# A change to a kernel

A Trainium2 kernel in Tile for eight cores. Each change is traced through the code before it is run; then its result is given, and at the end why.

## The inputs

From the reference program:

~~~python
D_MODEL = 1024
BATCH = 1
SEQ = 4096
DEPTH = 1
N_META = 16
RET_HEADS = 4
RET_WIDTH = D_MODEL // 2
RET_DV = RET_WIDTH // RET_HEADS
RET_DK = RET_DV // 2
RET_QK_WIDTH = RET_HEADS * RET_DK
CHUNK = 128
ROPE_BASE = 10000.0
POOL_WINDOWS = (2, 4, 8, 16)
POOL_GROUPS = len(POOL_WINDOWS)
POOL_WIDTH = D_MODEL // 2
POOL_CH = POOL_WIDTH // POOL_GROUPS
MIX_WIDTH = RET_WIDTH + POOL_WIDTH
IN_COLS = 2 * RET_QK_WIDTH + 2 * RET_WIDTH + POOL_WIDTH
N_GROUPS = 4
EXPERTS_PER_GROUP = 8
N_EXPERTS = N_GROUPS * EXPERTS_PER_GROUP
D_EXPERT = D_MODEL // 2
TOP_K = 2
MOE_BLOCK = 128
LN_EPS = 1e-5
GN_EPS = 1e-6
ALPHA = (2 * DEPTH) ** 0.25
BETA = (8 * DEPTH) ** -0.25
kernel_name = 'hybrid_retention_pool_hmoe'
_drawn_inputs = setup_float32
def setup_float32(seed: int = 0) -> dict:
    key = jax.random.key(0)
    ks = jax.random.split(key, 22)
    def nrm(k, shape, scale):
        return jax.random.normal(k, shape, jnp.float32) * scale
    return {
        'x': nrm(ks[0], (BATCH, SEQ, D_MODEL), 1.0),
        'meta_tokens': nrm(ks[1], (N_META, D_MODEL), 1.0),
        'ln_emb_g': 1.0 + nrm(ks[2], (D_MODEL,), 0.02),
        'ln_emb_b': nrm(ks[3], (D_MODEL,), 0.02),
        'w_in': nrm(ks[4], (DEPTH, D_MODEL, IN_COLS), D_MODEL ** -0.5),
        'pool_w': nrm(ks[5], (DEPTH, POOL_GROUPS, POOL_CH, POOL_CH), POOL_CH ** -0.5),
        'pool_b': nrm(ks[6], (DEPTH, POOL_GROUPS, POOL_CH), 0.01),
        'pool_scale': 1.0 + nrm(ks[7], (DEPTH, POOL_WIDTH), 0.02),
        'w_out': nrm(ks[8], (DEPTH, MIX_WIDTH, D_MODEL), BETA * MIX_WIDTH ** -0.5),
        'ln1_g': 1.0 + nrm(ks[9], (DEPTH, D_MODEL), 0.02),
        'ln1_b': nrm(ks[10], (DEPTH, D_MODEL), 0.02),
        'router_group_w': nrm(ks[11], (DEPTH, D_MODEL, N_GROUPS), D_MODEL ** -0.5),
        'router_group_b': nrm(ks[12], (DEPTH, N_GROUPS), 0.01),
        'router_expert_w': nrm(ks[13], (DEPTH, D_MODEL, N_EXPERTS), D_MODEL ** -0.5),
        'router_expert_b': nrm(ks[14], (DEPTH, N_EXPERTS), 0.01),
        'expert_w_gate': nrm(ks[15], (DEPTH, N_EXPERTS, D_MODEL, D_EXPERT), D_MODEL ** -0.5),
        'expert_w_up': nrm(ks[16], (DEPTH, N_EXPERTS, D_MODEL, D_EXPERT), D_MODEL ** -0.5),
        'expert_w_down': nrm(ks[17], (DEPTH, N_EXPERTS, D_EXPERT, D_MODEL), BETA * D_EXPERT ** -0.5),
        'ln2_g': 1.0 + nrm(ks[18], (DEPTH, D_MODEL), 0.02),
        'ln2_b': nrm(ks[19], (DEPTH, D_MODEL), 0.02),
    }
def setup_float32(seed=0):
    import zlib
    import numpy as np
    out = dict(_drawn_inputs(seed))
    spreads = {}
    factors = {'meta_tokens': 14.487,
     'pool_b': 7.91,
     'pool_scale': 5.467,
     'router_group_b': 19.037,
     'router_expert_b': 19.616,
     'ln2_g': 8.426,
     'ln2_b': 8.266,
     'ln_emb_b': 3.491}
    for name, (base, spread) in spreads.items():
        noise = np.random.default_rng([zlib.crc32(name.encode()), seed]).standard_normal(out[name].shape)
        drawn = base * np.exp(spread * noise) if base else spread * noise
        out[name] = __import__('jax').numpy.asarray(drawn.astype(out[name].dtype))
    for name, factor in factors.items():
        out[name] = (out[name] * factor).astype(out[name].dtype)
    return out
def setup_inputs():
    return {k: jnp.asarray(v).astype(jnp.bfloat16) for k, v in setup_float32(0).items()}
~~~

## The kernel

This version passes the check below. Parts that the changes do not touch are left out, as marked.

~~~python
import contextlib
import numpy as np
import ml_dtypes
import concourse.bass as bass
import concourse.tile as tile
from concourse import mybir
from concourse.libnrt import TRN2_NUM_CORES_PER_NODE as NODE, PhysicalAddress, get_dma_mask_from_physical, logical_to_physical_core_id
F32 = mybir.dt.float32
BF = mybir.dt.bfloat16
ALU = mybir.AluOpType
AF = mybir.ActivationFunctionType
AX = mybir.AxisListType
G8 = [list(range(8))]
P = 128
D = 1024
T = 4
NE = 32
PCW = 23 + 4 + 36 + 128 + 32 + 32 + 36 + 1 + 4
CAP = 60
OVER = 128 - CAP
NB = 9
NU = 8
NM = 13
NPOOL = 8
I32 = mybir.dt.int32
SAME = all(logical_to_physical_core_id(c, 0, trn_type="TRN2") == logical_to_physical_core_id(c, 1, trn_type="TRN2") for c in range(NODE))
ALPHA = 2.0 ** 0.25
NPBF = ml_dtypes.bfloat16
def input_shard_spec():
    return {}
def _consts():
# ... lines 32 to 51 left out
    for core in range(8):
        for half in range(2):
            for pair in range(2):
                g = gam[2 * pair + half]
                for cp in range(core):
                    wst[core, half * 64:half * 64 + 64, cp, pair] = g ** (512.0 * (core - 1 - cp))
                wst[core, half * 64:half * 64 + 64, 8, pair] = g ** (512.0 * core + 128.0)
    g128 = np.zeros((8, 128, 2))
# ... lines 60 to 66 left out
    def rows(a):
        return np.broadcast_to(np.asarray(a, np.float64)[None, None, :], (8, 128, len(a)))
    mine = np.arange(8.0)[:, None] + 8.0 * np.arange(4)[None, :]
    c["percore"] = np.concatenate([
# ... lines 71 to 73 left out
        rows(np.arange(36.0)), rows(np.ones(128)), rows((np.arange(8.0) * CAP + 1024.0 * np.arange(4)[:, None]).reshape(-1)), rows(np.tile(np.arange(8.0), 4) * (OVER - CAP) + 7.0 * CAP), rows(128.0 * np.arange(36)),
# ... lines 75 to 102 left out
def load_early(k):
    nc, cp, sp = k.nc, k.cpool, k.nc.sync
    cs = _consts()
    k.dram = {n: nc.inline_tensor(v, name="c_" + n) for n, v in cs.items()}
    pid, x = k.pid, k.ins["x"]
    k.m128 = cp.tile([P, 6, 128], BF, name="m128")
# ... lines 109 to 111 left out
    k.w_in = k.big.tile([P, 8, 2048], BF, name="w_in", offset=0)
    wi = k.ins["w_in"][0].rearrange("(k p) c -> p k c", p=128)
    sp.dma_start(out=k.w_in[:, 0:2, 0:512], in_=wi[:, 0:2, 0:512])
    k.xt = [k.big.tile([P, D], BF, name=f"x{t}", offset=(64 + 2 * t) * 1024) for t in range(T)]
    for t in range(2):
        sp.dma_start(out=k.xt[t][:], in_=x[0, bass.ds(pid * 512 + t * 128, 128), :])
    k.rows = k.big.tile([16, 128], BF, name="rows", offset=93 * 1024)
    k.rows2 = k.apool.tile([8, 128], BF, name="rows2")
    sp.dma_start(out=k.rows[0:8], in_=k.ins["ln_emb_g"][:].rearrange("(k p) -> k p", p=128))
    sp.dma_start(out=k.rows[8:16], in_=k.ins["ln_emb_b"][:].rearrange("(k p) -> k p", p=128))
    k.percore = cp.tile([P, PCW], F32, name="percore")
    sp.dma_start(out=k.percore[:], in_=k.dram["percore"][bass.ds(pid * 128, 128), :])
    sp.dma_start(out=k.w_in[:, 2:8, 0:512], in_=wi[:, 2:8, 0:512])
    k.rope = [k.big.tile([P, 2, 512], BF, name=f"rope{t}", offset=(72 + 2 * t) * 1024) for t in range(T)]
    def load_rope(t):
        sp.dma_start(out=k.rope[t][:], in_=k.dram["rope"][bass.ds(pid * 512 + t * 128, 128), :].rearrange("p (a b) -> p a b", a=2))
    sp.dma_start(out=k.xt[2][:], in_=x[0, bass.ds(pid * 512 + 256, 128), :])
    load_rope(0)
    sp.dma_start(out=k.xt[3][:], in_=x[0, bass.ds(pid * 512 + 384, 128), :])
    load_rope(1)
    sp.dma_start(out=k.w_in[:, :, 512:1024], in_=wi[:, :, 512:1024])
    load_rope(2)
    load_rope(3)
    k.xa = k.big.tile([32, D], BF, name="xa", offset=81 * 1024)
    k.xb = k.big.tile([32, D], BF, name="xb", offset=83 * 1024)
    for half in range(2):
        sp.dma_start(out=k.xa[16 * half:16 * half + 16], in_=x[0, bass.ds(k.hbase, 16), :])
        sp.dma_start(out=k.xb[16 * half:16 * half + 16], in_=k.ins["meta_tokens"][:, :])
    k.rope_ext = k.big.tile([32, 2, 256], BF, name="rope_ext", offset=91 * 1024)
    sp.dma_start(out=k.rope_ext[:], in_=k.dram["rope_ext"][:, :].rearrange("p (a b) -> p a b", a=2))
    sp.dma_start(out=k.w_in[:, :, 1536:2048], in_=wi[:, :, 1536:2048])
    sp.dma_start(out=k.rows2[0:4], in_=k.ins["pool_b"][0])
    sp.dma_start(out=k.rows2[4:8], in_=k.ins["pool_scale"][0].rearrange("(k p) -> k p", p=128))
    k.band = k.ov.tile([P, 4, 3, 128], BF, name="band", offset=8 * 1024)
    sp.dma_start(out=k.band[:], in_=k.dram["band"][:, :].rearrange("p (a b c) -> p a b c", a=4, b=3))
    k.pool_w = k.ov.tile([P, 4, 128], BF, name="pool_w", offset=11 * 1024)
    sp.dma_start(out=k.pool_w[:], in_=k.ins["pool_w"][0].rearrange("g c d -> c g d"))
    sp.dma_start(out=k.w_in[:, :, 1024:1536], in_=wi[:, :, 1024:1536])
    k.w_out = k.apool.tile([P, 8, D], BF, name="w_out")
    sp.dma_start(out=k.w_out[:], in_=k.ins["w_out"][0].rearrange("(k p) c -> p k c", p=128))
    k.bc = {}
    for n in ("ln1_g", "ln1_b"):
        k.bc[n] = cp.tile([P, D], BF, name="bc_" + n)
        sp.dma_start(out=k.bc[n][:], in_=k.ins[n][0].partition_broadcast(128))
    k.rw = k.apool.tile([P, 8, 36], BF, name="rw")
    sp.dma_start(out=k.rw[:, :, 32:36], in_=k.ins["router_group_w"][0].rearrange("(k p) c -> p k c", p=128))
    sp.dma_start(out=k.rw[:, :, 0:32], in_=k.ins["router_expert_w"][0].rearrange("(k p) c -> p k c", p=128))
    k.rb = k.apool.tile([P, 36], BF, name="rb")
    sp.dma_start(out=k.rb[:, 32:36], in_=k.ins["router_group_b"][0].partition_broadcast(128))
    sp.dma_start(out=k.rb[:, 0:32], in_=k.ins["router_expert_b"][0].partition_broadcast(128))
    pc = k.percore
    k.me, k.mine, k.i36, k.onesf = pc[:, 22:23], pc[:, 23:27], pc[:, 27:63], pc[:, 63:191]
    k.own_base, k.own_over, k.i36x128, k.pidx, k.mhalf = pc[:, 191:223], pc[:, 223:255], pc[:, 255:291], pc[:, 291:292], pc[:, 292:296]
def load_expert(k, name, kb, kk, after=None):
    nc = k.nc
    t_ = k.big.tile([P, 4 * kk, 4096 // kk], BF, name=name, offset=kb * 1024)
    if after is not None:
        nc.vector.tensor_copy(t_[:, 0:4 * kk:kk, 0:8], after)
    for g in range(4):
        nc.sync.dma_start(out=t_[:, g * kk:(g + 1) * kk], in_=k.ins[name][0, bass.ds(k.pid + 8 * g, 1)].rearrange("e (k p) c -> p (e k) c", p=128))
    return t_
def rstd(k, mv_mean, mv_var, n, w, eps, scale=1.0, name="rs"):
    nc = k.nc
    rs = k.small.tile([P, 2, w], F32, name=name)
    nc.gpsimd.tensor_scalar(rs[:n, 0], mv_var, scale * scale, eps * scale * scale, ALU.mult, ALU.add)
    nc.gpsimd.tensor_tensor(rs[:n, 0], rs[:n, 0], k.mhalf[:n, 0:w], ALU.pow)
    nc.vector.scalar_tensor_tensor(rs[:n, 1], mv_mean, -1.0, rs[:n, 0], ALU.mult, ALU.mult)
    return rs[:, 0], rs[:, 1]
def stats(k, parts, n=P):
    nc = k.nc
    st = k.small.tile([P, 2, 6], F32, name="st")
    for j in range(2):
        nc.vector.bn_stats(out=st[:n, j], in_=parts[j])
    mv = k.small.tile([P, 2], F32, name="mv")
    nc.vector.bn_aggr(out=mv[:n], in_=st[:n].rearrange("p a b -> p (a b)"))
    return mv
def embed_norm(k, src, n):
    nc = k.nc
    mv = stats(k, [src[:, 0:512], src[:, 512:1024]], n)
    rs, nmr = rstd(k, mv[:n, 0:1], mv[:n, 1:2], n, 1, 1e-5)
    xn = k.work.tile([P, D], BF, name="xn")
    nc.vector.tensor_scalar(xn[:n], src, rs[:n], nmr[:n], ALU.mult, ALU.add)
    return xn
def embed_T(k, xn, n, hT, off):
    nc = k.nc
    pt = k.ptr.tile([P, 8, 128], BF, name="tr")
    for j in range(8):
        nc.tensor.transpose(pt[:, j, :n], xn[:n, j * 128:(j + 1) * 128], k.ident[:n, :n])
    for j in range(8):
        if j % 2:
            nc.vector.tensor_scalar(hT[:, j, off:off + n], pt[:, j, :n], k.cols[:, j:j + 1], k.cols[:, 8 + j:9 + j], ALU.mult, ALU.add)
        else:
            nc.scalar.activation(hT[:, j, off:off + n], pt[:, j, :n], AF.Identity, bias=k.cols[:, 8 + j:9 + j], scale=k.cols[:, j:j + 1])
def proj(k, hT, off, n, a, b):
    nc = k.nc
    ps = k.pmm.tile([P, 512], F32, name="mm")
    for j in range(8):
        nc.tensor.matmul(ps[:n, :b - a], lhsT=hT[:, j, off:off + n], rhs=k.w_in[:, j, a:b], start=(j == 0), stop=(j == 7))
    return ps
def rope(k, ps, n, nh, tab, out, i):
    nc = k.nc
    w = nh * 64
    a, b = k.ra[i % 2], k.rb_[i % 2]
    nc.vector.tensor_tensor(a[:n, :w], ps[:n, :w], tab[:, 0, :], ALU.mult)
    pv = ps[:n, :w].rearrange("p (h s d) -> p h s d", s=2, d=32)
    bv = b[:n, :w].rearrange("p (h s d) -> p h s d", s=2, d=32)
    tv = tab[:, 1, :].rearrange("p (h s d) -> p h s d", s=2, d=32)
    for s in range(2):
        nc.vector.tensor_tensor(bv[:, :, s, :], pv[:, :, 1 - s, :], tv[:, :, s, :], ALU.mult)
    nc.gpsimd.tensor_tensor(out, a[:n, :w], b[:n, :w], ALU.add)
def kv_state(k, kt, vt, n):
    nc = k.nc
    kv = k.pmm.tile([P, 512], F32, name="mm")
    for h in range(4):
        o = 64 * (h % 2)
        nc.tensor.matmul(kv[o:o + 64, (h // 2) * 128:(h // 2) * 128 + 128], lhsT=kt[:n, h * 64:h * 64 + 64], rhs=vt[:n, h * 128:h * 128 + 128], start=True, stop=True)
    return kv
def phase_a(k):
    nc, ap, cp, pc = k.nc, k.apool, k.cpool, k.percore
    def early(name, shape, kb, dt=BF):
        return k.big.tile(shape, dt, name=name, offset=int(kb * 1024))
# ... lines 233 to 237 left out
    k.ra = [early(f"ra{i}", [P, 512], 87 + i) for i in range(2)]
    k.rb_ = [early(f"rb{i}", [P, 512], 89 + i) for i in range(2)]
    def over(name, shape, kb, dt=BF):
        return k.ov.tile(shape, dt, name=name, offset=int(kb * 1024))
# ... lines 242 to 244 left out
    hT = ap.tile([P, 8, 512], BF, name="hT")
    mixT = ap.tile([P, 8, 512], BF, name="mixT")
    v = [over(f"v{t}", [P, 512], 4 + t) if t < 2 else ap.tile([P, 512], BF, name=f"v{t}") for t in range(T)]
    sg = [over(f"sg{t}", [P, 512], t) if t < 2 else ap.tile([P, 512], BF, name=f"sg{t}") for t in range(T)]
    kvg = [ap.tile([P, 2, 128], F32, name=f"kvg{t}") if t < 3 else early("kvg3", [P, 2, 128], 92, F32) for t in range(T)]
    qz = [ap.tile([P, 2, 2, 128], BF, name=f"qz{t}") for t in range(T)]
    sT = [over(f"sT{t}", [P, 4, 128], 2 + t) if t < 2 else ap.tile([P, 4, 128], BF, name=f"sT{t}") for t in range(T)]
    Rf = [ap.tile([P, 2, 128], F32, name=f"R{i}") for i in range(2)]
    Rb = [ap.tile([P, 2, 128], BF, name=f"Rb{t}") for t in range(T)]
    k.cols = ap.tile([P, 32], F32, name="cols")
    k.lg = cp.tile([P, T, 40], F32, name="lg")
# ... lines 256 to 260 left out
    def cols(a, b):
        pt = k.ptr.tile([P, 8, 128], BF, name="tr")
        nc.tensor.transpose(pt[:, 0, :b - a], (k.rows2 if a else k.rows)[:], k.ident[:b - a, :b - a])
        nc.vector.tensor_copy(k.cols[:, a:b], pt[:, 0, :b - a])
    def do_qk(t):
        rope(k, proj(k, hT, t * 128, P, 0, 512), P, 8, k.rope[t], qk[t][:], t)
    def do_v(t):
        nc.scalar.copy(v[t][:], proj(k, hT, t * 128, P, 512, 1024)[:])
    def do_kv(t):
        kv = kv_state(k, qk[t][:, 256:512], v[t], P)
        for pr in range(2):
            nc.scalar.mul(kvg[t][:, pr], kv[:, pr * 128:pr * 128 + 128], g128[pr])
        if t:
            prev = kvg[0] if t == 1 else loc[t - 2]
            for pr in range(2):
                out = locb[:, pr] if t == T - 1 else loc[t - 1][:, pr]
                nc.vector.scalar_tensor_tensor(out, prev[:, pr], g128[pr], kvg[t][:, pr], ALU.mult, ALU.add)
    cols(0, 16)
    xn0 = embed_norm(k, k.xt[0][:], P)
    xn1 = embed_norm(k, k.xt[1][:], P)
# ... lines 281 to 308 left out
    def qkT(t):
        pt = k.ptr.tile([P, 8, 128], BF, name="tr")
        for j in range(4):
            nc.tensor.transpose(pt[:, j], qk[t][:, j * 128:j * 128 + 128], k.ident)
        nc.vector.tensor_copy(kT[t][:], pt[:, 2:4])
        nc.scalar.copy(qz[t][0:64, :, 0], pt[0:64, 0:2])
        nc.vector.tensor_copy(qz[t][64:128, :, 1], pt[64:128, 0:2])
    def scores(t):
        sc = k.pmm.tile([P, 512], F32, name="mm")
        for pr in range(2):
            nc.tensor.matmul(sc[:, pr * 256:pr * 256 + 256], lhsT=kT[t][:, pr], rhs=qz[t][:, pr].rearrange("p a b -> p (a b)"), start=True, stop=True)
        nc.vector.tensor_tensor(sT[t][:], sc[:].rearrange("p (h i) -> p h i", h=4), k.causal.unsqueeze(1).broadcast_to([P, 4, 128]), ALU.mult)
    def do_u(t):
        nc.scalar.copy(u[t][:], proj(k, hT, t * 128, P, 1536, 2048)[:])
    def do_gate(t):
        nc.scalar.activation(sg[t][:], proj(k, hT, t * 128, P, 1024, 1536)[:], AF.Silu)
    def pool1(t):
        pp = k.pmm.tile([P, 512], F32, name="mm")
        for g in range(4):
            cs = slice(g * 128, g * 128 + 128)
            nc.tensor.matmul(pp[:, cs], lhsT=u[t][:, cs], rhs=k.band[:, g, 0], start=True, stop=False)
            if t == 0:
                nc.tensor.matmul(pp[:, cs], lhsT=ue[:, cs], rhs=k.band[:32, g, 2], start=False, stop=True)
            else:
                nc.tensor.matmul(pp[:, cs], lhsT=u[t - 1][96:128, cs], rhs=k.band[96:128, g, 1], start=False, stop=True)
        nc.scalar.copy(pT[t % 2][:], pp[:])
    def pool2(t):
        p2 = k.pmm.tile([P, 512], F32, name="mm")
        for g in range(4):
            cs = slice(g * 128, g * 128 + 128)
            nc.tensor.matmul(p2[:, cs], lhsT=k.pool_w[:, g], rhs=pT[t % 2][:, cs], start=True, stop=True)
        for g in range(4):
            nc.scalar.activation(mixT[:, 4 + g, t * 128:t * 128 + 128], p2[:, g * 128:g * 128 + 128], AF.Identity, bias=k.cols[:, 28 + g:29 + g], scale=k.cols[:, 24 + g:25 + g])
    kvp = kv_state(k, ke, ve, 16)
    for pr in range(2):
        nc.vector.tensor_scalar(Rf[0][:, pr], kvp[:, pr * 128:pr * 128 + 128], pc[:, 16 + pr:17 + pr], None, ALU.mult)
    def ret_out(t):
        ro = k.pmm.tile([P, 512], F32, name="mm")
        for h in range(4):
            hs = slice(h * 128, h * 128 + 128)
            nc.tensor.matmul(ro[:, hs], lhsT=sT[t][:, h], rhs=v[t][:, hs], start=True, stop=False)
            nc.tensor.matmul(ro[:, hs], lhsT=qz[t][:, h // 2, h % 2], rhs=Rb[t][:, h // 2], start=False, stop=True)
        if t < T - 1:
            a, b = Rf[t % 2], Rf[(t + 1) % 2]
            for pr in range(2):
                nc.vector.scalar_tensor_tensor(b[:, pr], a[:, pr], g128[pr], kvg[t][:, pr], ALU.mult, ALU.add)
            nc.vector.tensor_copy(Rb[t + 1][:], b[:])
        return ro
    def group_norm(t, ro):
        st = k.small.tile([P, 4, 6], F32, name="gst")
        mv = k.small.tile([P, 4, 2], F32, name="gmv")
        for h in range(4):
            nc.vector.bn_stats(out=st[:, h], in_=ro[:, h * 128:h * 128 + 128])
            nc.vector.bn_aggr(out=mv[:, h], in_=st[:, h])
        rs, nmr = rstd(k, mv[:, :, 0], mv[:, :, 1], P, 4, 1e-6, scale=ALPHA, name="grs")
        rn = k.work.tile([P, 512], BF, name="rn")
        for h in range(4):
            hs = slice(h * 128, h * 128 + 128)
            nc.scalar.activation(rn[:, hs], ro[:, hs], AF.Identity, bias=nmr[:, h:h + 1], scale=rs[:, h:h + 1])
        nc.vector.tensor_tensor(rn[:], rn[:], sg[t][:], ALU.mult)
        return rn
    def ret_T(t, rn):
        pt = k.ptr.tile([P, 8, 128], BF, name="tr")
        for h in range(4):
            nc.tensor.transpose(pt[:, h], rn[:, h * 128:h * 128 + 128], k.ident)
        nc.scalar.copy(mixT[:, 0:4, t * 128:t * 128 + 128], pt[:, 0:4])
    def out_proj(t):
        ts = slice(t * 128, t * 128 + 128)
        po = []
        for j in range(2):
            p_ = k.pmm.tile([P, 512], F32, name="mm")
            for i, kk in enumerate((4, 5, 6, 7, 0, 1, 2, 3)):
                nc.tensor.matmul(p_[:], lhsT=mixT[:, kk, ts], rhs=k.w_out[:, kk, j * 512:j * 512 + 512], start=(i == 0), stop=False)
            for kk in range(4):
                nc.tensor.matmul(p_[:, kk * 128:kk * 128 + 128], lhsT=hT[:, 4 * j + kk, ts], rhs=k.ident, start=False, stop=(kk == 3))
            po.append(p_)
        return po
    def ln1(t, po):
        h1 = cp.tile([P, D], BF, name=f"h1_{t}")
        k.h1.append(h1)
        layer_norm(k, po, h1, "ln1_g", "ln1_b", ALPHA)
    def logits(t):
        pt = k.ptr.tile([P, 8, 128], BF, name="tr")
        h1T = k.work.tile([P, 8, 128], BF, name="h1T")
        for j in range(8):
            nc.tensor.transpose(pt[:, j], k.h1[t][:, j * 128:j * 128 + 128], k.ident)
        nc.vector.tensor_copy(h1T[:, 0:4], pt[:, 0:4])
        nc.scalar.copy(h1T[:, 4:8], pt[:, 4:8])
        ps = k.pmm.tile([P, 512], F32, name="mm")
        for j in range(8):
            nc.tensor.matmul(ps[:, :36], lhsT=h1T[:, j], rhs=k.rw[:, j], start=(j == 0), stop=(j == 7))
        route_tile(k, t, ps)
    k.h1 = []
    qkT(0)
    nc.scalar.copy(ue[:], proj(k, hTe, 0, 32, 1536, 2048)[:32])
    scores(0)
    qkT(1)
    do_u(0)
    scores(1)
    qkT(2)
    do_u(1)
    scores(2)
    qkT(3)
    cols(16, 24)
    nc.vector.tensor_tensor(k.cols[:, 28:32], k.cols[:, 16:20], k.cols[:, 20:24], ALU.mult)
    nc.vector.tensor_scalar(k.cols[:, 28:32], k.cols[:, 28:32], 1.0 / ALPHA, None, ALU.mult)
    nc.vector.tensor_scalar(k.cols[:, 24:28], k.cols[:, 20:24], 1.0 / ALPHA, None, ALU.mult)
    pool1(0)
    scores(3)
    k.wu = load_expert(k, "expert_w_up", 32, 8)
    for n in ("ln2_g", "ln2_b"):
        k.bc[n] = k.cpool.tile([P, D], BF, name="bc_" + n)
        nc.sync.dma_start(out=k.bc[n][:], in_=k.ins[n][0].partition_broadcast(128))
    clear(k, 0, 8 * CAP, 120)
    pool1(1)
    pool2(0)
    do_gate(0)
    pool2(1)
    for c in range(8):
        for pr in range(2):
            nc.vector.scalar_tensor_tensor(Rf[0][:, pr], every[:, c, pr], pc[:, 2 * c + pr:2 * c + pr + 1], Rf[0][:, pr], ALU.mult, ALU.add)
    nc.vector.tensor_copy(Rb[0][:], Rf[0][:])
    do_gate(1)
    ro0 = ret_out(0)
    do_u(2)
    rn0 = group_norm(0, ro0)
    ro1 = ret_out(1)
    do_u(3)
    rn1 = group_norm(1, ro1)
    ret_T(0, rn0)
    po0 = out_proj(0)
    ret_T(1, rn1)
    ln1(0, po0)
    k.ag_h1(0)
    po1 = out_proj(1)
    do_gate(2)
    ln1(1, po1)
    logits(0)
    do_gate(3)
    logits(1)
    pool1(2)
    payload(k, 0)
    k.ag_h1(1)
    pool1(3)
    pool2(2)
    ro2 = ret_out(2)
    pool2(3)
    first = wave1(k)
    next(first)
    rn2 = group_norm(2, ro2)
    ro3 = ret_out(3)
    next(first)
    ret_T(2, rn2)
    po2 = out_proj(2)
    next(first)
    rn3 = group_norm(3, ro3)
    ln1(2, po2)
    k.ag_h1(2)
    ret_T(3, rn3)
    po3 = out_proj(3)
    logits(2)
    next(first, None)
    ln1(3, po3)
    logits(3)
    payload(k, 1)
    k.ag_h1(3)
def layer_norm(k, parts, out, g, b, scale=1.0):
    nc = k.nc
    mv = stats(k, [p[:] for p in parts])
    rs, nmr = rstd(k, mv[:, 0:1], mv[:, 1:2], P, 1, 1e-5 / (scale * scale))
    normalize(k, parts, out, g, b, rs, nmr)
def normalize(k, parts, out, g, b, rs, nmr):
    nc = k.nc
    xn = k.work.tile([P, D], BF, name="xn")
    for j in range(2):
        js = slice(j * 512, j * 512 + 512)
        nc.scalar.activation(xn[:, js], parts[j][:], AF.Identity, bias=nmr, scale=rs)
        nc.vector.tensor_tensor(xn[:, js], xn[:, js], k.bc[g][:, js], ALU.mult)
        nc.vector.tensor_tensor(out[:, js], xn[:, js], k.bc[b][:, js], ALU.add)
def route_tile(k, t, ps):
    nc, lg = k.nc, k.lg
    nc.vector.tensor_tensor(lg[:, t, 0:36], ps[:, :36], k.rb[:], ALU.add)
    gi = k.small.tile([P, 8], mybir.dt.uint32, name="gi")
    nc.vector.max_with_indices(k.gm[:, t], gi[:], lg[:, t, 32:40])
    gif = k.small.tile([P, 1], F32, name="gif")
    nc.vector.tensor_copy(gif[:], gi[:, 0:1])
    off = k.small.tile([P, 4], F32, name="goff")
    nc.vector.tensor_scalar(off[:], k.i36[:, 0:4], gif[:], -1.0e30, ALU.not_equal, ALU.mult)
    msk = k.small.tile([P, 32], F32, name="emsk")
    nc.vector.tensor_tensor(msk[:].rearrange("p (g e) -> p g e", g=4), lg[:, t, 0:32].rearrange("p (g e) -> p g e", g=4), off[:].unsqueeze(2).broadcast_to([P, 4, 8]), ALU.add)
    nc.vector.max_with_indices(k.em[:, t], k.ei[:, t], msk[:])
    nc.vector.tensor_copy(k.pay[:, t], k.ei[:, t, 0:2])
def weights(k):
    nc, mp = k.nc, k.mpool
    d = mp.tile([P, T, 4], F32, name="gd")
    nc.vector.tensor_tensor(d[:], k.lg[:, :, 32:36], k.gm[:, :, 0:1].broadcast_to([P, T, 4]), ALU.subtract)
    th = mp.tile([P, T, 4], F32, name="gth")
    nc.scalar.activation(th[:], d[:], AF.Tanh, scale=0.5)
    dd = mp.tile([P, T], F32, name="edd")
    nc.vector.tensor_tensor(dd[:], k.em[:, :, 0], k.em[:, :, 1], ALU.subtract)
    t2 = mp.tile([P, T], F32, name="et2")
    nc.scalar.activation(t2[:], dd[:], AF.Tanh, scale=0.5)
    den = mp.tile([P, T, 4], F32, name="gden")
# ... lines 512 to 514 left out
    gs = mp.tile([P, T], F32, name="gs")
    nc.vector.tensor_reduce(gs[:], th[:], AX.X, ALU.add)
    gp = mp.tile([P, T], F32, name="gp")
    nc.vector.reciprocal(gp[:], gs[:])
    k.w12 = mp.tile([P, T, 2], F32, name="w12")
# ... lines 520 to 522 left out
def payload(k, w):
    nc, cc = k.nc, k.cc
    pt = k.ptr.tile([P, 8, 128], BF, name="tr")
    nc.tensor.transpose(pt[:4, 0], k.pay[:, 2 * w:2 * w + 2].rearrange("p a b -> p (a b)"), k.ident)
    payT = k.small.tile([4, 128], BF, name="payT")
    nc.vector.tensor_copy(payT[:], pt[:4, 0])
    inc = cc.remote_dma_broadcast_einops(k.every_r[w][:], payT[:], remote_sem=cc.sems[1 + w], repeat="R p f -> S p R f")
    cc.wait_inc(cc.sems[1 + w], inc, acquire=[k.every_r[w][:]])
def members(k, w, M):
    nc = k.nc
    pt = k.ptr.tile([P, 8, 128], BF, name="tr")
    for c in range(8):
        nc.tensor.transpose(pt[:, c, 0:4], k.every_r[w][:, c], k.ident[:4, :4])
    E = k.E[w]
    nc.vector.tensor_copy(E[:].rearrange("p v (t c) -> p c t v", c=8), pt[:, :, 0:4].rearrange("p c (t v) -> p c t v", v=2))
    M2 = k.small.tile([P, 4, 16], BF, name="M2", bufs=2)
    mine = k.mine.unsqueeze(2).broadcast_to([P, 4, 16])
    nc.vector.tensor_tensor(M, E[:, 0:1].broadcast_to([P, 4, 16]), mine, ALU.is_equal)
    nc.vector.tensor_tensor(M2[:], E[:, 1:2].broadcast_to([P, 4, 16]), mine, ALU.is_equal)
    nc.vector.tensor_tensor(M, M, M2[:], ALU.add)
def any_of(k, M, n, out):
    nc = k.nc
    A2 = k.small.tile([P, 2, 32], BF, name="A2", bufs=2)
    nc.vector.tensor_tensor(A2[:, :, 0:n], M[:, 0:2], M[:, 2:4], ALU.add)
    nc.vector.tensor_tensor(out, A2[:, 0, 0:n], A2[:, 1, 0:n], ALU.add)
def wave1(k):
    nc = k.nc
    def over(name, shape, off, dt=F32):
        return k.ov.tile(shape, dt, name=name, offset=off)
# ... lines 552 to 565 left out
    nc.vector.memset(sinc[:, 0:1], 0.0)
    yield
    MAf = MA[:].rearrange("p a b -> p (a b)")
    ps = k.pmm.tile([P, 512], F32, name="mm")
# ... lines 570 to 583 left out
    for i in range(16):
        (nc.gpsimd if i >= 13 else nc.vector).tensor_scalar(lo[:, i], k.i128b, slo[:, i:i + 1], None, ALU.is_equal)
    yield
    pl = k.pmm.tile([P, 512], F32, name="mm")
    plv = pl[:, 0:8].rearrange("p (v b) -> p v b", v=2)
    for i in range(16):
        nc.tensor.matmul(plv, lhsT=lo[:, i], rhs=rhs[:, :, i], start=(i == 0), stop=(i == 15))
    nc.vector.tensor_copy(L[:], plv)
    nc.vector.scalar_tensor_tensor(tok[:], L[:, 1], 128.0, L[:, 0], ALU.mult, ALU.add)
    for g in range(4):
        xg = over(f"xg1_{g}", [P, D], 8192 + 2048 * g, BF)
        nc.gpsimd.indirect_dma_start(out=xg[:], out_offset=None, in_=k.h1all[0:2048, :], in_offset=bass.IndirectOffsetOnAxis(ap=tok[:, g:g + 1], axis=0))
        k.xg1.append(xg)
    return_rows(k, cr[:], slice(0, 16), r1, rr, rri, rhl)
    nc.vector.tensor_scalar(left[:], slo[:], 128.0, None, ALU.is_ge)
    for v in range(2):
        nc.vector.tensor_tensor(rhr[:, v], MAv, k.V[:, v, 0:16].unsqueeze(2).broadcast_to([P, 16, 4]), ALU.mult)
    yield
    pr = k.pmm.tile([P, 512], F32, name="mm")
    prv = pr[:, 0:8].rearrange("p (v b) -> p v b", v=2)
    for i in range(16):
        nc.tensor.matmul(prv, lhsT=lo[:, i], rhs=rhr[:, :, i], start=(i == 0), stop=(i == 15))
    nc.vector.tensor_copy(L2[:], prv)
    nc.vector.tensor_scalar(L2[:, 1], L2[:, 1], -1.0, None, ALU.add)
    nc.vector.scalar_tensor_tensor(ret[:], L2[:, 0], 32.0, L2[:, 1], ALU.mult, ALU.add)
def return_rows(k, rank, cols, r1, rr, rri, rhl):
    nc = k.nc
    nc.vector.tensor_scalar(r1[:], rank, float(CAP), None, ALU.is_ge)
    nc.vector.tensor_tensor(rr[:], rank, k.own_base[:, cols], ALU.add)
    nc.vector.tensor_tensor(r1[:], r1[:], k.own_over[:, cols], ALU.mult)
    nc.vector.tensor_tensor(rr[:], rr[:], r1[:], ALU.add)
    nc.vector.tensor_scalar(rri[:], rr[:], 1.0, None, ALU.add)
    nc.vector.tensor_scalar(rhl[:, 0], rri[:], 5, None, ALU.arith_shift_right)
    nc.vector.tensor_scalar(rhl[:, 1], rri[:], 31, None, ALU.bitwise_and)
    nc.vector.tensor_copy(k.V[:, :, cols], rhl[:])
def wave2(k):
    nc, mp = k.nc, k.mpool
    sinc = mp.tile([P, 129], F32, name="sinc")
    nc.vector.memset(sinc[:, 0:1], 0.0)
    MA = mp.tile([P, 5, 32], BF, name="MA")
    nc.vector.tensor_tensor(MA[:, 0:4, 0:16], k.MA1[:, 0:4], k.left[:].unsqueeze(1).broadcast_to([P, 4, 16]), ALU.mult)
    members(k, 1, MA[:, 0:4, 16:32])
    any_of(k, MA, 32, MA[:, 4])
    yield
    MAc = mp.tile([P, 4, 32], BF, name="MAc")
    MAf = MA[:].rearrange("p a b -> p (a b)")
    ps = k.pmm.tile([P, 512], F32, name="mm")
    nc.tensor.matmul(ps[:, 256:384], lhsT=k.ones, rhs=MAf[:, 0:128], start=True, stop=True)
    nc.tensor.matmul(ps[:, 0:160], lhsT=k.tri, rhs=MAf, start=True, stop=True)
    nc.vector.tensor_tensor_scan(sinc[:, 1:129], k.onesf, ps[:, 256:384], 0.0, ALU.mult, ALU.add)
    ends = sinc[:, 0:129:32]
    n4 = mp.tile([P, 4], F32, name="n4")
    nc.vector.tensor_tensor(n4[:], ends[:, 1:5], ends[:, 0:4], ALU.subtract)
    sl = mp.tile([P, 4, 32], F32, name="sl")
    nc.vector.tensor_tensor(sl[:], sinc[:, 0:128].rearrange("p (a b) -> p a b", a=4), ps[:, 0:128].rearrange("p (a b) -> p a b", a=4), ALU.add)
    rank = mp.tile([P, 16], F32, name="rank")
    nc.vector.tensor_copy(rank[:], ps[:, 144:160])
    nbi = mp.tile([P, 4], I32, name="nbi")
    nc.vector.tensor_scalar(nbi[:], n4[:], 1.0 / 128, 127.0 / 128 - 0.5 + 1.0 / 256, ALU.mult, ALU.add)
    k.nb = nb = mp.tile([P, 5], F32, name="nb")
    nc.vector.memset(nb[:, 0:1], 0.0)
    nc.vector.tensor_tensor_scan(nb[:, 1:5], k.onesf[:, 0:4], nbi[:], 0.0, ALU.mult, ALU.add)
    adj = mp.tile([P, 4], F32, name="adj")
    nc.vector.scalar_tensor_tensor(adj[:], nb[:, 0:4], 128.0, ends[:, 0:4], ALU.mult, ALU.subtract)
    nc.vector.tensor_tensor(sl[:], sl[:], adj[:].unsqueeze(2).broadcast_to([P, 4, 32]), ALU.add)
    nc.vector.tensor_tensor(sl[:], sl[:], MA[:, 0:4], ALU.mult)
    s2 = mp.tile([P, 2, 32], F32, name="s2")
    nc.vector.tensor_tensor(s2[:], sl[:, 0:2], sl[:, 2:4], ALU.add)
    nc.vector.tensor_tensor(s2[:, 0], s2[:, 0], s2[:, 1], ALU.add)
    slot = mp.tile([P, 32], F32, name="slot")
    none = mp.tile([P, 32], F32, name="none")
    nc.vector.tensor_scalar(none[:], MA[:, 4], -128.0 * 64, 128.0 * 64, ALU.mult, ALU.add)
    nc.vector.tensor_tensor(slot[:], s2[:, 0], none[:], ALU.add)
    k.slo = mp.tile([P, 32], F32, name="slo")
    shi_i = mp.tile([P, 32], I32, name="shi_i")
    nc.vector.tensor_scalar(shi_i[:], slot[:], 1.0 / 128, -63.5 / 128, ALU.mult, ALU.add)
    nc.vector.scalar_tensor_tensor(k.slo[:], shi_i[:], -128.0, slot[:], ALU.mult, ALU.add)
    k.shi = mp.tile([P, 32], F32, name="shi")
    nc.vector.tensor_tensor(k.shi[:], slot[:], k.slo[:], ALU.subtract)
    yield
    r1, rr = mp.tile([P, 16], F32, name="rr1"), mp.tile([P, 16], F32, name="rr")
    rri, rhl = mp.tile([P, 16], I32, name="rri"), mp.tile([P, 2, 16], I32, name="rhl")
    one_hots(k)
    yield
    k.tok2, k.oh2 = lists(k, 0, NB)
    for b in range(3):
        k.xg[4 + b] = gather(k, k.tok2, b)
    block_groups(k)
    yield
    return_rows(k, rank[:], slice(16, 32), r1, rr, rri, rhl)
    yield
    k.ret2 = ret_lists(k, k.oh2, 0, NB)
    k.counts = max_count(k)
    next(k.counts)
    yield
    next(k.counts, None)
    k.mxr = nc.values_load(k.mci[0:1, 0:1], engines=(mybir.EngineType.SP, mybir.EngineType.Pool), min_val=0, max_val=128, skip_runtime_bounds_check_because="computed below 129")
    with k.tc.If(k.mxr > CAP):
        clear(k, 8 * CAP, 1024, 68)
    yield
    weights(k)
    owner = owner_side(k)
    next(owner)
    yield
    next(owner, None)
def clear(k, a, b, p):
    for t in range(T):
        rows = k.sendb[t * 1024 + a:t * 1024 + b, :]
        q = 4 * (b - a) // p
        k.nc.sync.dma_start(out=rows.rearrange("(p q) (a b) -> p (q a) b", p=p, a=4), in_=k.zero[:p].unsqueeze(1).broadcast_to([p, q, 256]))
def owner_side(k):
    nc, mp = k.nc, k.mpool
    i8 = k.i36[:, 0:8]
    oi = mp.tile([P, T, 2], I32, name="oi")
    nc.vector.tensor_copy(oi[:], k.ei[:, :, 0:2])
    nc.vector.tensor_scalar(oi[:], oi[:], 7, None, ALU.bitwise_and)
    eif = mp.tile([P, T, 2], F32, name="eif")
    nc.vector.tensor_copy(eif[:], oi[:])
    O = mp.tile([P, 2, T, 8], BF, name="O")
    for j in range(2):
        nc.vector.tensor_tensor(O[:, j], eif[:, :, j:j + 1].broadcast_to([P, T, 8]), i8.unsqueeze(1).broadcast_to([P, T, 8]), ALU.is_equal)
    Os = mp.tile([P, T, 8], BF, name="Os")
    nc.vector.tensor_tensor(Os[:], O[:, 0], O[:, 1], ALU.add)
    yield
    ps = k.pmm.tile([P, 512], F32, name="mm")
    nc.tensor.matmul(ps[:, 0:32], lhsT=k.tri, rhs=Os[:].rearrange("p a b -> p (a b)"), start=True, stop=True)
    recv = mp.tile([P, 2, T], F32, name="recv")
    tm = mp.tile([P, T, 8], F32, name="rtm")
    rd = mp.tile([P, 2, T], F32, name="rrd")
# ... lines 713 to 718 left out
    ov = mp.tile([P, 2, T], F32, name="rov")
    nc.vector.tensor_scalar(ov[:], ej, float(OVER - CAP), 7.0 * CAP, ALU.mult, ALU.add)
    nc.vector.tensor_tensor(rd[:], rd[:], ov[:], ALU.mult)
    k.recv_i = mp.tile([P, 2, T], I32, name="recv_i")
    nc.vector.tensor_tensor(k.recv_i[:], recv[:], rd[:], ALU.add)
    k.dg = mp.tile([P, T, 2, 128], BF, name="dg")
    for t in range(T):
        for j in range(2):
            nc.gpsimd.tensor_scalar(k.dg[:, t, j], k.ident, k.w12[:, t, j:j + 1], 1.0 / ALPHA, ALU.mult, ALU.mult)
def block_groups(k):
    nc, mp, nb = k.nc, k.mpool, k.nb
    eg = mp.tile([P, 36], F32, name="eg")
    nc.vector.tensor_scalar(eg[:], k.i36, nb[:, 1:2], None, ALU.is_ge)
    for g in (2, 3):
        nc.vector.scalar_tensor_tensor(eg[:], k.i36, nb[:, g:g + 1], eg[:], ALU.is_ge, ALU.add)
    k.egi = mp.tile([P, 40], I32, name="egi")
    nc.vector.tensor_copy(k.egi[:, 0:36], eg[:])
    nc.vector.tensor_copy(k.egi[:, 36:37], nb[:, 4:5])
def max_count(k):
    nc, mp = k.nc, k.mpool
    i8 = k.i36[:, 0:8]
    ei = mp.tile([P, 64], I32, name="mc_i")
# ... lines 741 to 743 left out
    ef = mp.tile([P, 64], BF, name="mc_f")
    nc.vector.tensor_copy(ef[:], ei[:])
    oa = mp.tile([P, 8, 64], BF, name="oa")
    nc.vector.tensor_tensor(oa[:], ef[:].unsqueeze(1).broadcast_to([P, 8, 64]), i8.unsqueeze(2).broadcast_to([P, 8, 64]), ALU.is_equal)
    ob = mp.tile([P, 8, 32], BF, name="ob")
    nc.vector.tensor_tensor(ob[:], oa[:, :, 0:32], oa[:, :, 32:64], ALU.add)
    yield
    pc_ = k.pmm.tile([P, 512], F32, name="mm")
    nc.tensor.matmul(pc_[:, 0:256], lhsT=k.ones, rhs=ob[:].rearrange("p a b -> p (a b)"), start=True, stop=True)
    mx = mp.tile([P, 1], F32, name="mxc")
    nc.vector.tensor_reduce(mx[:], pc_[:, 0:256], AX.X, ALU.max)
    k.mci = mp.tile([P, 1], I32, name="mci")
    nc.vector.tensor_copy(k.mci[:], mx[:])
def list_of(k, oh, n, vals, name):
    nc, mp = k.nc, k.mpool
    rhs = mp.tile([P, 2, 32, n], BF, name=f"rhs_{name}{n}")
# ... lines 760 to 764 left out
    ps = k.pmm.tile([P, 512], F32, name="mm")
# ... lines 766 to 768 left out
    L = mp.tile([P, 2, n], F32, name=f"L_{name}{n}")
    nc.vector.tensor_copy(L[:], psv)
    return L
def one_hots(k):
    for i in range(32):
        (k.nc.gpsimd if i >= 32 - NPOOL else k.nc.vector).tensor_scalar(k.lo[:, i], k.i128b, k.slo[:, i:i + 1], None, ALU.is_equal)
def lists(k, b0, n):
    nc, mp = k.nc, k.mpool
    oh = mp.tile([P, 32, n], BF, name=f"oh_hi{n}")
    nc.vector.tensor_tensor(oh[:], k.shi[:].unsqueeze(2).broadcast_to([P, 32, n]), k.i36x128[:, b0:b0 + n].unsqueeze(1).broadcast_to([P, 32, n]), ALU.is_equal)
    L = list_of(k, oh, n, (None, k.ptile[:, 32:64]), "tok")
    tok = mp.tile([P, n], I32, name=f"tok{b0}")
    nc.vector.scalar_tensor_tensor(tok[:], L[:, 1], 128.0, L[:, 0], ALU.mult, ALU.add)
    return tok, oh
def ret_lists(k, oh, b0, n):
    nc, mp = k.nc, k.mpool
    L = list_of(k, oh, n, (k.V[:, 0], k.V[:, 1]), "ret")
    nc.vector.tensor_scalar(L[:, 1], L[:, 1], -1.0, None, ALU.add)
    ret = mp.tile([P, n], I32, name=f"ret{b0}")
    nc.vector.scalar_tensor_tensor(ret[:], L[:, 0], 32.0, L[:, 1], ALU.mult, ALU.add)
    return ret
def gather(k, tok, b, name="xg", bufs=3):
    nc = k.nc
    xg = k.mwork.tile([P, D], BF, name=name, bufs=bufs)
    nc.gpsimd.indirect_dma_start(out=xg[:], out_offset=None, in_=k.h1all[:, :], in_offset=bass.IndirectOffsetOnAxis(ap=tok[:, b:b + 1], axis=0))
    return xg
def run_blocks(k, blocks, xg, gathers, hooks=None):
    nc, wk = k.nc, k.mwork
    def hook():
        if hooks is not None:
            next(hooks, None)
    def xT_of(xg):
        pt = k.ptr.tile([P, 8, 128], BF, name="tr")
        for j in range(8):
            nc.tensor.transpose(pt[:, j], xg[:, j * 128:j * 128 + 128], k.ident)
        xT = wk.tile([P, 8, 128], BF, name="xT")
        nc.vector.tensor_copy(xT[:], pt[:])
        return xT
    def of(eg, n, j):
        return slice(eg * n + j, eg * n + j + 1) if isinstance(eg, int) else bass.ds(eg * n + j, 1)
    def half(xT, w, eg):
        ps = k.pmm.tile([P, 512], F32, name="mm")
        for j in range(8):
            nc.tensor.matmul(ps[:], lhsT=xT[:, j], rhs=w[:, of(eg, 8, j)], start=(j == 0), stop=(j == 7))
        return ps
    def aT_of(a):
        pt = k.ptr.tile([P, 8, 128], BF, name="tr")
        for j in range(4):
            nc.tensor.transpose(pt[:, j], a[:, j * 128:j * 128 + 128], k.ident)
        aT = wk.tile([P, 4, 128], BF, name="aT")
        nc.vector.tensor_copy(aT[:], pt[:, 0:4])
        return aT
    def down(aT, ret, eg):
        y = wk.tile([P, D], BF, name="y", bufs=3)
        for h in range(2):
            py = k.pmm.tile([P, 512], F32, name="mm")
            for j in range(4):
                nc.tensor.matmul(py[:], lhsT=aT[:, j], rhs=k.wd[:, of(eg, 4, j), h * 512:h * 512 + 512], start=(j == 0), stop=(j == 3))
            (nc.scalar.copy if h else nc.vector.tensor_copy)(y[:, h * 512:h * 512 + 512], py[:])
        nc.gpsimd.indirect_dma_start(out=k.sendb[:, :], out_offset=bass.IndirectOffsetOnAxis(ap=ret(), axis=0), in_=y[:], in_offset=None, oob_is_err=False)
    xT = xT_of(xg[0])
    prev = None
    for i, block in enumerate([*blocks, None]):
        if block is not None:
# ... lines 833 to 837 left out
            pg = half(xT, k.wg, eg)
            sl = wk.tile([P, 512], BF, name="silu")
            nc.scalar.activation(sl[:], pg[:], AF.Silu)
        if prev:
            aT = aT_of(prev[0])
        hook()
        if block is not None:
            pu = half(xT, k.wu, eg)
            act = wk.tile([P, 512], BF, name="act")
            nc.vector.tensor_tensor(act[:], sl[:], pu[:], ALU.mult)
            if i + 1 < len(blocks):
                xT = xT_of(xg[i + 1])
        if prev:
            down(aT, prev[1], prev[2])
        hook()
        if block is not None:
            prev = (act, ret, eg)
    return prev[0]
def more_blocks(k, b0):
    tok, oh = lists(k, b0, NM)
    ret = ret_lists(k, oh, b0, NM)
    xg = {0: gather(k, tok, 0), 1: gather(k, tok, 1)}
    def later(b):
        def go():
            xg[b] = gather(k, tok, b)
        return go
    run_blocks(k, [((b0 + b,), lambda b=b: ret[:, b:b + 1]) for b in range(NM)], xg, {b - 2: later(b) for b in range(2, NM)})
def moe(k):
    nc, tc = k.nc, k.tc
    k.lo = k.mpool.tile([P, 32, 128], BF, name="oh_lo")
    k.xg = xg = dict(enumerate(k.xg1))
    def later(b):
        def go():
            xg[4 + b] = gather(k, k.tok2, b, "xg_ahead", 1) if b >= NU else gather(k, k.tok2, b)
        return go
    second = [((b,), lambda b=b: k.ret2[:, b:b + 1]) for b in range(NB)]
    blocks = [(g, lambda g=g: k.ret1[:, g:g + 1]) for g in range(4)] + second[:NU]
    last = run_blocks(k, blocks, xg, {1 + b: later(b) for b in range(3, NB)}, wave2(k))
    k.done = k.mpool.tile([P, 2], F32, name="done")
    nc.vector.tensor_scalar(k.done[:], last[:, 0:2], 0.0, 1e-5 / (ALPHA * ALPHA), ALU.mult, ALU.add)
    regs = nc.values_load(k.egi[0:1, 36:37], min_val=0, max_val=36, skip_runtime_bounds_check_because="computed below 37")
    with tc.If(regs > NU):
        last = run_blocks(k, second[NU:], {b - NU: xg[4 + b] for b in range(NU, NB)}, {})
        nc.vector.tensor_scalar(k.done[:], last[:, 0:2], 0.0, 1e-5 / (ALPHA * ALPHA), ALU.mult, ALU.add)
        for b0 in range(NB, 35, NM):
            with tc.If(regs > b0):
                more_blocks(k, b0)
def finish(k, out):
    nc, tc = k.nc, k.tc
    root = k.mpool.tile([P, 1], F32, name="root")
    nc.scalar.activation(root[:], k.done[:, 1:2], AF.Sqrt)
    k.eps2 = k.done[:, 0:1]
    land = k.big.tile([P, 8, T, D], BF, name="land", offset=32 * 1024)
    ov = out.rearrange("(r t p) d -> t p r d", t=T, p=P)
    engines = [mybir.EngineType.Pool, mybir.EngineType.SP]
    with tc.collective(replica_groups=G8, shared_outs=[land[:]] + [r[:, :] for r in k.recvb], sems=2 * T + 1) as cc:
        def a2a(t, a, b, sem):
            dst, src = k.recvb[t][a:b, :], k.sendb[t * 1024 + a:t * 1024 + b, :]
            inc = cc.remote_dma_broadcast_einops(dst.flatten(), src.flatten(), remote_sem=cc.sems[sem], rearrange="R (S c) -> S (R c)")
            return dst, inc
        def results(t):
            dst, inc = a2a(t, 0, 8 * CAP, t)
            cc.wait_inc(cc.sems[t], inc, acquire=[dst])
        def send(t, o):
            for arm in tc.SwitchCoreId(engines, n=NODE if SAME else 4 * NODE):
                place = arm.node_id_4 & 1
                rank = arm.logical % 8
                phys = [logical_to_physical_core_id((arm.logical - rank + r) % NODE, place, trn_type="TRN2") for r in range(8)]
                masks = [get_dma_mask_from_physical(p, phys[0]) for p in phys]
                to = PhysicalAddress.from_phys(phys[0])
                cc.remote_dma(land[:, rank, t], o[:], remote_sem=cc.sems[T + t], pid=to.pnc, routing_id=to.rid, dma_engine_mask=masks[rank])
                if rank == 0:
                    cc.wait_inc(cc.sems[T + t], sum(bin(m).count("1") for m in masks), acquire=[land[:, :, t]])
                    nc.sync.dma_start(out=ov[t], in_=land[:, :, t])
        with tc.If(k.mxr > CAP):
            sent = [a2a(t, 8 * CAP, 1024, 2 * T) for t in range(T)]
            cc.wait_inc(cc.sems[2 * T], sum(i for _, i in sent), acquire=[d for d, _ in sent])
        with tc.manual_schedule(engines={mybir.EngineType.Pool}):
# ... lines 916 to 924 left out
            for t in range(T):
                o = k.mwork.tile([P, D], BF, name="o")
                combine(k, t, ys[t], o)
                send(t, o)
def gather_results(k, t):
    nc = k.nc
    ys = []
    for j in range(2):
        yg = k.big.tile([P, D], BF, name=f"yg{t}{j}", offset=(4 * t + 2 * j) * 1024)
        nc.gpsimd.indirect_dma_start(out=yg[:], out_offset=None, in_=k.recvb[t][:, :], in_offset=bass.IndirectOffsetOnAxis(ap=k.recv_i[:, j, t:t + 1], axis=0))
        ys.append(yg)
    return ys
def combine(k, t, ys, o):
    nc, wk = k.nc, k.mwork
    po = []
    for h in range(2):
        hs = slice(h * 512, h * 512 + 512)
        p_ = k.pmm.tile([P, 512], F32, name="mm")
# ... lines 943 to 947 left out
    rs = k.small.tile([P, 3], F32, name="rs2")
# ... lines 949 to 952 left out
def kernel(tc, ins, outs):
# ... lines 954 to 958 left out
    k.h1all = nc.dram_tensor("h1all", [4096, D], BF)
    k.sendb = nc.dram_tensor("sendb", [T * 1024, D], BF)
    k.recvb = [nc.dram_tensor(f"recvb{t}", [1024, D], BF) for t in range(T)]
    def ag_h1(t):
        dst = k.h1all[t * 1024:t * 1024 + 1024, :].rearrange("(r p) d -> p r d", p=P)
        sem = k.cc.sems[3 + t // 2]
        k.h1_inc += k.cc.remote_dma_broadcast_einops(dst, k.h1[t][:], remote_sem=sem, repeat="R p d -> S p R d", exact_deps=True)
        if t % 2:
            k.cc.wait_inc(sem, k.h1_inc, acquire=[k.h1all[(t - 1) * 1024:(t + 1) * 1024, :]])
            k.h1_inc = 0
    k.h1_inc = 0
    k.xg1 = []
    k.ag_h1 = ag_h1
    with (
        tc.sbuf_pool(name="const", bufs=1) as k.cpool,
# ... lines 974 to 979 left out
    ):
        k.every_st = k.cpool.tile([P, 8, 2, 128], BF, name="every_st")
        k.every_r = [k.cpool.tile([4, 8, 128], BF, name=f"every_r{w}") for w in range(2)]
        k.E = [k.cpool.tile([P, 2, 16], BF, name=f"E{w}") for w in range(2)]
        k.V = k.cpool.tile([P, 2, 32], BF, name="V")
        k.zero = k.cpool.tile([P, 256], BF, name="zero")
        k.gm = k.cpool.tile([P, T, 8], F32, name="gm")
        k.em = k.cpool.tile([P, T, 8], F32, name="em")
        k.ei = k.cpool.tile([P, T, 8], mybir.dt.uint32, name="ei")
        k.pay = k.cpool.tile([P, T, 2], BF, name="pay")
        with contextlib.ExitStack() as st:
            k.cc = st.enter_context(tc.collective(replica_groups=G8, shared_outs=[k.every_st[:], k.every_r[0][:], k.every_r[1][:], k.h1all[:, :]], sems=5))
            with tc.sbuf_pool(name="work", bufs=2) as k.work, tc.sbuf_pool(name="apool", bufs=1) as k.apool:
                load_early(k)
                phase_a(k)
# ... lines 995 to 1000 left out
~~~

## The check

Each version is built for the chip and then run in the instruction-level simulator with its race detector on. The run must end, and the outputs must be finite and agree with the reference within bounds. A version can fail by a data race, a semaphore race, a deadlock, NaN or inf, wrong values, a read of memory that it has not written, or a refusal by the build. The simulator fills memory that was never written with NaN and refuses most reads of bytes that still belong to an earlier tile. Tile gives a tile its slot at its first write; tiles of one tag take their slots in the order in which the code first writes them, while other ready work may be reordered; a deadlock over slots is found when the kernel is built. The race detector takes semaphore waits and drains, with what follows from them, as order. Queue order serves between TensorE's matmuls and transposes, except in the row-tile case below; on another engine it does not order a compute instruction's write after an earlier compute instruction's read, whatever the distance. It also counts as data races, when nothing orders them, two engines on one PSUM bank and 32-partition quadrant, reads included; two matmuls from different row tiles of one tiling mode into one bank and quadrant; and two Pool instructions in which different Q7 cores both read or both write the same 16 partitions, the cores being counted from each operand's start partition. A wait on an engine's compute instruction covers its earlier compute instructions. Most reads of SBUF or PSUM bytes last written under another tensor's name are refused, padding included.

## Change 1, to the kernel above

~~~diff
--- before.py
+++ after.py
@@ -153,10 +153,10 @@
     for n in ("ln1_g", "ln1_b"):
         k.bc[n] = cp.tile([P, D], BF, name="bc_" + n)
         sp.dma_start(out=k.bc[n][:], in_=k.ins[n][0].partition_broadcast(128))
-    k.rw = k.apool.tile([P, 8, 36], BF, name="rw")
+    k.rw = cp.tile([P, 8, 36], BF, name="rw")
     sp.dma_start(out=k.rw[:, :, 32:36], in_=k.ins["router_group_w"][0].rearrange("(k p) c -> p k c", p=128))
     sp.dma_start(out=k.rw[:, :, 0:32], in_=k.ins["router_expert_w"][0].rearrange("(k p) c -> p k c", p=128))
-    k.rb = k.apool.tile([P, 36], BF, name="rb")
+    k.rb = cp.tile([P, 36], BF, name="rb")
     sp.dma_start(out=k.rb[:, 32:36], in_=k.ins["router_group_b"][0].partition_broadcast(128))
     sp.dma_start(out=k.rb[:, 0:32], in_=k.ins["router_expert_b"][0].partition_broadcast(128))
     pc = k.percore
@@ -403,75 +403,81 @@
     nc.scalar.copy(ue[:], proj(k, hTe, 0, 32, 1536, 2048)[:32])
     scores(0)
     qkT(1)
-    do_u(0)
     scores(1)
     qkT(2)
-    do_u(1)
     scores(2)
     qkT(3)
-    cols(16, 24)
-    nc.vector.tensor_tensor(k.cols[:, 28:32], k.cols[:, 16:20], k.cols[:, 20:24], ALU.mult)
-    nc.vector.tensor_scalar(k.cols[:, 28:32], k.cols[:, 28:32], 1.0 / ALPHA, None, ALU.mult)
-    nc.vector.tensor_scalar(k.cols[:, 24:28], k.cols[:, 20:24], 1.0 / ALPHA, None, ALU.mult)
-    pool1(0)
+    do_u(0)
     scores(3)
     k.wu = load_expert(k, "expert_w_up", 32, 8)
     for n in ("ln2_g", "ln2_b"):
         k.bc[n] = k.cpool.tile([P, D], BF, name="bc_" + n)
         nc.sync.dma_start(out=k.bc[n][:], in_=k.ins[n][0].partition_broadcast(128))
     clear(k, 0, 8 * CAP, 120)
-    pool1(1)
-    pool2(0)
-    do_gate(0)
-    pool2(1)
     for c in range(8):
         for pr in range(2):
             nc.vector.scalar_tensor_tensor(Rf[0][:, pr], every[:, c, pr], pc[:, 2 * c + pr:2 * c + pr + 1], Rf[0][:, pr], ALU.mult, ALU.add)
     nc.vector.tensor_copy(Rb[0][:], Rf[0][:])
-    do_gate(1)
+    do_gate(0)
+    cols(16, 24)
+    nc.vector.tensor_tensor(k.cols[:, 28:32], k.cols[:, 16:20], k.cols[:, 20:24], ALU.mult)
+    nc.vector.tensor_scalar(k.cols[:, 28:32], k.cols[:, 28:32], 1.0 / ALPHA, None, ALU.mult)
+    nc.vector.tensor_scalar(k.cols[:, 24:28], k.cols[:, 20:24], 1.0 / ALPHA, None, ALU.mult)
     ro0 = ret_out(0)
-    do_u(2)
+    pool1(0)
     rn0 = group_norm(0, ro0)
     ro1 = ret_out(1)
-    do_u(3)
+    do_u(1)
+    pool2(0)
     rn1 = group_norm(1, ro1)
+    do_gate(1)
     ret_T(0, rn0)
     po0 = out_proj(0)
-    ret_T(1, rn1)
     ln1(0, po0)
     k.ag_h1(0)
+    pool1(1)
+    ret_T(1, rn1)
+    pool2(1)
     po1 = out_proj(1)
+    ln1(1, po1)
+    do_u(2)
+    logits(0)
+    do_u(3)
     do_gate(2)
-    ln1(1, po1)
-    logits(0)
-    do_gate(3)
     logits(1)
-    pool1(2)
     payload(k, 0)
     k.ag_h1(1)
+    do_gate(3)
+    ro2 = ret_out(2)
+    pool1(2)
+    rn2 = group_norm(2, ro2)
+    ro3 = ret_out(3)
     pool1(3)
-    pool2(2)
-    ro2 = ret_out(2)
-    pool2(3)
     first = wave1(k)
     next(first)
-    rn2 = group_norm(2, ro2)
-    ro3 = ret_out(3)
+    pool2(2)
+    pool2(3)
+    rn3 = group_norm(3, ro3)
     next(first)
     ret_T(2, rn2)
     po2 = out_proj(2)
     next(first)
-    rn3 = group_norm(3, ro3)
     ln1(2, po2)
     k.ag_h1(2)
     ret_T(3, rn3)
     po3 = out_proj(3)
-    logits(2)
-    next(first, None)
     ln1(3, po3)
-    logits(3)
-    payload(k, 1)
-    k.ag_h1(3)
+    def rest():
+        logits(2)
+        next(first, None)
+        yield
+        logits(3)
+        payload(k, 1)
+        k.ag_h1(3)
+        yield
+        yield
+        yield from wave2(k)
+    k.rest = rest()
 def layer_norm(k, parts, out, g, b, scale=1.0):
     nc = k.nc
     mv = stats(k, [p[:] for p in parts])
@@ -625,7 +631,6 @@
     members(k, 1, MA[:, 0:4, 16:32])
     any_of(k, MA, 32, MA[:, 4])
     yield
-    MAc = mp.tile([P, 4, 32], BF, name="MAc")
     MAf = MA[:].rearrange("p a b -> p (a b)")
     ps = k.pmm.tile([P, 512], F32, name="mm")
     nc.tensor.matmul(ps[:, 256:384], lhsT=k.ones, rhs=MAf[:, 0:128], start=True, stop=True)
@@ -660,7 +665,6 @@
     nc.vector.scalar_tensor_tensor(k.slo[:], shi_i[:], -128.0, slot[:], ALU.mult, ALU.add)
     k.shi = mp.tile([P, 32], F32, name="shi")
     nc.vector.tensor_tensor(k.shi[:], slot[:], k.slo[:], ALU.subtract)
-    yield
     r1, rr = mp.tile([P, 16], F32, name="rr1"), mp.tile([P, 16], F32, name="rr")
     rri, rhl = mp.tile([P, 16], I32, name="rri"), mp.tile([P, 2, 16], I32, name="rhl")
     one_hots(k)
@@ -872,7 +876,7 @@
         return go
     second = [((b,), lambda b=b: k.ret2[:, b:b + 1]) for b in range(NB)]
     blocks = [(g, lambda g=g: k.ret1[:, g:g + 1]) for g in range(4)] + second[:NU]
-    last = run_blocks(k, blocks, xg, {1 + b: later(b) for b in range(3, NB)}, wave2(k))
+    last = run_blocks(k, blocks, xg, {1 + b: later(b) for b in range(3, NB)}, k.rest)
     k.done = k.mpool.tile([P, 2], F32, name="done")
     nc.vector.tensor_scalar(k.done[:], last[:, 0:2], 0.0, 1e-5 / (ALPHA * ALPHA), ALU.mult, ALU.add)
     regs = nc.values_load(k.egi[0:1, 36:37], min_val=0, max_val=36, skip_runtime_bounds_check_because="computed below 37")
~~~

### Trace

1. Hunks in order.
 - `k.rw` and `k.rb` move from `k.apool` to `cp`: 8·36·2 = 576 bytes and 72 bytes per partition.
 - The phase_a schedule is rewritten. do_u, do_gate, pool1, pool2 and cols(16, 24) change places, touching `u`, `sg`, `pT`, `mixT`, `k.cols` and PSUM tags "mm" and "tr".
 - logits(2), the end of wave1, logits(3), payload(k, 1) and ag_h1(3) go into a generator `rest()`, which ends with `yield from wave2(k)`.
 - `MAc` (4·32·2 = 256 bytes) leaves wave2.
 - One `yield` leaves wave2, just before `r1, rr`.
 - moe passes `k.rest` as the hooks in place of `wave2(k)`.

2. Deferred routing: does the new home of `rw` and `rb` outlive its readers? logits reads `k.rw[:, j]` and route_tile reads `k.rb[:]`. The const pool also holds `k.h1[t]`, `k.lg`, `k.em` and `k.pay`, and its `with` opens outside the one of apool. The DMAs in load_early still write both tiles under the new handles, columns 32:36 and 0:32, which is all 36. Growth is 648 bytes in const before padding. Closed by `k.rw = cp.tile(...)`.

3. Does `k.work` survive into the hooks? logits does `h1T = k.work.tile(...)`, while the printed `with` for work covers load_early and phase_a. Lines 995 to 1000 are left out, and so are most lines of combine, so what `k.work` names later cannot be read. The question stays open and carries no verdict.

4. Hook counting. run_blocks calls hook() twice per step, and 12 blocks plus the None step give 13 steps, so 26 calls.
 - Call 1 runs logits(2) and the last wave1 segment, which writes `ret[:]`. The first `down` is at i = 1, after call 3, so its index list exists.
 - Call 2 runs logits(3), payload(k, 1) and ag_h1(3). Call 3 is empty.
 - Call 4 runs `members(k, 1, ...)` and `any_of`. Call 5 runs through one_hots. Call 6 runs lists and the gathers `k.xg[4 + b]` for b = 0..2.
 - `xT_of(xg[4])` comes at i = 3, after call 7. Call 6 is earlier.
 - Call 8 writes `k.ret2`; second-wave block 0 is scattered at i = 5, after call 11.
 The remaining wave2 segments fit in the 26 calls.

5. Do the waits move with the deferred block? ag_h1(2) is still in phase_a and adds to `k.h1_inc`. ag_h1(3) adds and then waits on `cc.sems[4]` with both increments, then zeroes the count. payload(k, 1) waits on `cc.sems[2]`. The sum is intact, and the acquire covers `k.h1all[2048:4096]`, which the wave2 gathers read after call 2.

6. Pool path by tile.
 - pool1(0) reads `u[0]` and `ue`: do_u(0) and the copy into `ue` precede it.
 - pool1(1) reads `u[1]` and `u[0]`: do_u(1) precedes.
 - pool1(2) and pool1(3) read `u[1..3]`: do_u(2) and do_u(3) precede.
 - `pT[0]` goes pool1(0), pool2(0), pool1(2), pool2(2); `pT[1]` goes pool1(1), pool2(1), pool1(3), pool2(3). No overwrite precedes its reader.
 - pool2 reads `k.cols[:, 24:32]`, written right after cols(16, 24), before ret_out(0).
 - `mixT[:, 4:8]` for t is written before out_proj(t) for all four t.

7. Retention path. Rb[0] is written after the loop over `every`, before ret_out(0). ret_out(0) writes Rb[1], read by ret_out(1); ret_out(2) follows and uses Rb[2] from ret_out(1). ret_out(3) comes after ret_out(2). Order holds.

8. Gate path, tile by tile. group_norm(t, ro) ends with `nc.vector.tensor_tensor(rn[:], rn[:], sg[t][:], ALU.mult)`. The only printed writer of `sg[t]` is do_gate: `nc.scalar.activation(sg[t][:], proj(...)[:], AF.Silu)`. Calls in the new order:
 - t = 0: do_gate(0) after the Rb[0] copy, group_norm(0) after pool1(0). Write first.
 - t = 1: `ro1 = ret_out(1)`, do_u(1), pool2(0), `rn1 = group_norm(1, ro1)`, then `do_gate(1)`. Read first.
 - t = 2: do_gate(2) before logits(1), group_norm(2) after pool1(2). Write first.
 - t = 3: do_gate(3) before ret_out(2), group_norm(3) after pool2(3). Write first.

9. Is there another writer of `sg[1]` before that read? The old list had do_gate(1) right after the Rb[0] copy; the diff removes that call, and the only other one added is below group_norm(1). `sg[1]` is `over("sg1", [P, 512], 1)`, bytes 1024 to 2047 of the ov pool. The printed ov neighbours sit elsewhere: sg0 at 0, sT0 and sT1 at 2 and 3 KiB, v0 and v1 at 4 and 5 KiB, band at 8 KiB. The left-out lines 281 to 308 sit among the projections; none is shown to write it, and the passing version kept this call in the printed list.

10. Can the scheduler put the write first? Dependencies follow the traced order. The multiply is traced before the activation, so the pair is recorded as a write after a read, and the activation has to wait for the multiply. No reordering moves the Silu ahead of its reader. The VectorE multiply for t = 1 therefore reads 512 bf16 per partition under the name sg1 with nothing written under that name. The bytes are either never written or the remains of something else; both are refused. If it went on, the bytes would reach ret_T(1), out_proj(1) and h1 of tile 1.

11. Remaining place: wave1's first segment now precedes pool2(2) and pool2(3). Its offsets are in the left-out lines 552 to 565, and `pool_w` lies at 11 to 12 KiB; the printed xg1 tiles (8 to 16 KiB) are written in a later segment, after pool2(3). Nothing printed collides.

12. Weighing. The read of `sg[1]` ahead of do_gate(1) holds on every schedule and comes in the first half of the phase. The open points of steps 3 and 11 are only possible and come later. The likeliest first report is a read of unwritten memory in group_norm(1); a build-time complaint about the slot of a tile read before its first write is a lesser possibility.

Verdict before the run: it reads memory that it has not written, or goes out of bounds (chance of passing: 4 in 100).

### Result

The version read memory that it had not written, or went out of bounds.

~~~text
concourse.bass_interp.WorkerFailure: Worker process crashed during simulation: 1 (exit code 1), 5 (exit code 1), 7 (exit code 1)
Worker 1 raised RuntimeError: Attempt to read data for sbuf tensor sg1_227 (id: 72) accessed memory that's uninitialized
(The other workers' errors are in this exception's `raised`, and on stderr.)
~~~

## Trying a fix

Step 8 found this fault. The message's sbuf tensor `sg1_227` is `sg[1]`, read uninitialized by the multiply in `group_norm(1, ro1)` because the change put `do_gate(1)` on the line below it. A repair has to write the gate first; the other three tiles already do.

~~~diff
--- before.py
+++ after.py
@@ -430,6 +430,6 @@
     do_u(1)
     pool2(0)
+    do_gate(1)
     rn1 = group_norm(1, ro1)
-    do_gate(1)
     ret_T(0, rn0)
     po0 = out_proj(0)
~~~

With the swap, the Silu writes all 512 columns of `sg[1]` before the multiply is traced, so the read gets a real dependency on it. One more "mm" tile is taken while `ro1` is live, but its activation frees it without waiting for `ro1`. Two faults could still be hidden: a placed tile of wave1's first segment over something `pool2(2)` or `pool2(3)` reads, and `k.work` in the deferred `logits`. Both rest on left-out lines. Chance of passing: 82 in 100.

The patched version passed the check.

The run confirms that with `do_gate(1)` above `group_norm(1, ro1)` the whole version passes, though not on a chip. The patch cures the fault: the multiply now reads what the Silu wrote. It gives up only the place of one call below group_norm(1); the rest of the new schedule and `k.rest` stay. The two hidden faults that the forecast feared in left-out lines did not show.

## Why change 1 failed

The rule is that a tile's writer must be traced before its reader, because Tile takes its dependencies from the order of the code. Before the change, `do_gate(1)` stood ahead of `ret_out(0)` and so ahead of every group_norm call. Why the build let the read through is not shown.

On a chip the multiply would scale the normalised rows of tile 1 by whatever those SBUF bytes held, and the product would reach h1 of tile 1 and its routing.

The trace in hindsight. The right cause was reached. Steps 8 and 9 decided it: only t = 1 has the read first, and no other printed line writes that tile. Step 10 rightly denied the scheduler a rescue. Step 5 words one thing wrongly: `ag_h1(3)` and `payload(k, 1)` do not themselves wait, since `cc.wait_inc` only declares the count, and this core's later accesses of the buffers in `acquire=` wait for it. Its sum of the increments and its order of the gathers stand.

The counts that hold on recounting are 576 + 72 = 648 bytes, 13 steps with 26 hook calls, and hook call 6 ahead of the transpose that follows call 7.

Steps 3 and 11 rested on left-out lines. The patched version keeps the deferred `k.rest` and the early wave1 segment and passes, so neither doubt showed as a fault in the simulator. The build complaint of step 12, held as a lesser possibility, did not come.

To carry over. When a Tile schedule written as a list of calls is reordered, pair every tile's producer call with its consumer call for each index separately, since one index can be reversed while the others stay right.
